# A change to a kernel

A Trainium2 kernel in Tile for eight cores. Each change is traced through the code before it is run; then its result is given, and at the end why.

## The inputs

From the reference program:

~~~python
D_MODEL = 2048
BATCH = 1
SEQ = 256
DEPTH = 2
RET_HEADS = 4
RET_HEAD_DIM = D_MODEL // 8
RET_V_DIM = D_MODEL // 8
RET_W = RET_HEADS * RET_HEAD_DIM
RET_VW = RET_HEADS * RET_V_DIM
RET_CHUNK = 128
ROPE_BASE = 10000.0
LRU_W = D_MODEL // 2
LRU_BLOCKS = 8
LRU_BW = LRU_W // LRU_BLOCKS
LRU_CONV = 4
LRU_C = 8.0
MOBA_HEADS = 16
MOBA_HEAD_DIM = D_MODEL // MOBA_HEADS
MOBA_W = MOBA_HEADS * MOBA_HEAD_DIM
MOBA_BLOCK = 256
MOBA_TOPK = 3
MOBA_QCHUNK = 32
REL_BUCKETS = 32
REL_MAX_DIST = 128
D_FF = 11 * D_MODEL // 4
FFN_CONV = 3
EPS = 1e-6
EV_IN = 3 * RET_W + RET_VW + 2 * LRU_W
EV_CAT = RET_VW + LRU_W
OD_IN = 3 * MOBA_W
kernel_name = "hybrid_retention_rglru_moba_convffn"
_drawn_inputs = setup_float32
def setup_float32(seed: int = 0) -> dict:
    key = jax.random.key(0)
    ks = jax.random.split(key, 24)
    ne = (DEPTH + 1) // 2
    no = DEPTH // 2
    f32 = jnp.float32
    def nrm(k, shape, fan):
        return jax.random.normal(k, shape, f32) * (fan ** -0.5)
    def gain(k, shape):
        return 1.0 + 0.02 * jax.random.normal(k, shape, f32)
    def small(k, shape):
        return 0.01 * jax.random.normal(k, shape, f32)
    u = jax.random.uniform(ks[11], (ne, LRU_W), f32, minval=0.9, maxval=0.999)
    p = u ** (1.0 / LRU_C)
    lam = jnp.log(p) - jnp.log1p(-p)
    return {
        "x": jax.random.normal(ks[0], (BATCH, SEQ, D_MODEL), f32),
        "norm_mix": gain(ks[1], (DEPTH, D_MODEL)),
        "norm_ffn": gain(ks[2], (DEPTH, D_MODEL)),
        "ev_w_in": nrm(ks[3], (ne, D_MODEL, EV_IN), D_MODEL),
        "ret_norm": gain(ks[4], (ne, RET_VW)),
        "lru_conv_w": nrm(ks[5], (ne, LRU_CONV, LRU_W), LRU_CONV),
        "lru_conv_b": small(ks[6], (ne, LRU_W)),
        "lru_w_a": nrm(ks[7], (ne, LRU_BLOCKS, LRU_BW, LRU_BW), LRU_BW),
        "lru_b_a": small(ks[8], (ne, LRU_W)),
        "lru_w_i": nrm(ks[9], (ne, LRU_BLOCKS, LRU_BW, LRU_BW), LRU_BW),
        "lru_b_i": small(ks[10], (ne, LRU_W)),
        "lru_lambda": lam,
        "ev_w_out": nrm(ks[12], (ne, EV_CAT, D_MODEL), EV_CAT),
        "od_w_in": nrm(ks[13], (no, D_MODEL, OD_IN), D_MODEL),
        "q_norm": gain(ks[14], (no, MOBA_HEAD_DIM)),
        "k_norm": gain(ks[15], (no, MOBA_HEAD_DIM)),
        "od_w_out": nrm(ks[16], (no, MOBA_W, D_MODEL), MOBA_W),
        "rel_bias": 0.1 * jax.random.normal(ks[17], (REL_BUCKETS, MOBA_HEADS), f32),
        "ffn_w_up": nrm(ks[18], (DEPTH, D_MODEL, 2 * D_FF), D_MODEL),
        "ffn_conv_w": nrm(ks[19], (DEPTH, FFN_CONV, 2 * D_FF), FFN_CONV),
        "ffn_conv_b": small(ks[20], (DEPTH, 2 * D_FF)),
        "ffn_w_down": nrm(ks[21], (DEPTH, D_FF, D_MODEL), D_FF),
    }
def setup_float32(seed=0):
    import zlib
    import numpy as np
    out = dict(_drawn_inputs(seed))
    spreads = {}
    factors = {'norm_ffn': 2.71,
     'ret_norm': 6.013,
     'lru_conv_b': 2.689,
     'lru_b_a': 64.0,
     'lru_b_i': 54.247,
     'q_norm': 8.0,
     'k_norm': 8.0,
     'rel_bias': 26.333,
     'ffn_conv_b': 5.542}
    for name, (base, spread) in spreads.items():
        noise = np.random.default_rng([zlib.crc32(name.encode()), seed]).standard_normal(out[name].shape)
        drawn = base * np.exp(spread * noise) if base else spread * noise
        out[name] = __import__('jax').numpy.asarray(drawn.astype(out[name].dtype))
    for name, factor in factors.items():
        out[name] = (out[name] * factor).astype(out[name].dtype)
    return out
def setup_inputs():
    return {k: jnp.asarray(v).astype(jnp.bfloat16) for k, v in setup_float32(0).items()}
~~~

## The kernel

This version passes the check below. Parts that the changes do not touch are left out, as marked.

~~~python
import math
import numpy as np
import ml_dtypes
import concourse.bass as bass
from concourse import mybir
BF = mybir.dt.bfloat16
F16 = mybir.dt.float16
F32 = mybir.dt.float32
ALU = mybir.AluOpType
ACT = mybir.ActivationFunctionType
AX = mybir.AxisListType
EPS = 1e-6
NEG = -1e30
ALLC = ("core_a", "core_b", "hbm")
GROUPS = [list(range(8))]
def input_shard_spec():
    return {
        "norm_ffn": (None, ALLC),
        "ev_w_out": (None, None, ALLC),
        "od_w_out": (None, None, ALLC),
        "rel_bias": (None, ALLC),
        "ffn_w_down": (None, None, ALLC),
    }
# ... lines 24 to 48 left out
def kernel(tc, ins, outs):
# ... lines 50 to 59 left out
    rr_d = nc.dram_tensor("rr_scratch", [2, 384], BF)
    pid = nc.partition_id()
    V, S, P, T, SP = nc.vector, nc.scalar, nc.gpsimd, nc.tensor, nc.sync
    import contextlib
    es = contextlib.ExitStack()
    with es:
        cp = es.enter_context(tc.sbuf_pool(name="const", bufs=1))
        wp = es.enter_context(tc.sbuf_pool(name="wts", bufs=1))
# ... lines 68 to 71 left out
        def ct(shape, dt, name):
            return cp.tile(shape, dt, name=name, tag=name)
        def bt(shape, dt, tag):
            return bp.tile(shape, dt, name=tag, tag=tag)
# ... lines 76 to 87 left out
        def wk(shape, dt, tag):
            g_ = groups_.get(tag, tag)
            return sp.tile(shape, dt, name=tag, tag=g_, bufs=nbufs.get(g_, 2))
        def mm_ps(shape, dt=F32):
            return pm.tile(shape, dt, name="mm", tag="mm")
        def ax_ps(shape, dt=F32):
            return pa.tile(shape, dt, name="ax", tag="ax")
        bulk = []
        def bulk_dma(depth=3, **kw):
            ins_ = SP.dma_start(**kw)
            if len(bulk) >= depth:
                tc.add_manual_dep(ins_.ins, bulk[-depth].ins.name,
                                  mybir.DependencyInfo(mybir.DependencyClass.Sync, mybir.DependencyReason.DATA),
                                  reason="pace bulk loads")
            bulk.append(ins_)
            return ins_
        rows = ct([128, 128], BF, "rows")
        V.memset(rows[:], 0.0)
        S.dma_start(out=rows[0:16, :], in_=ins["norm_mix"][0, :].rearrange("(a b) -> a b", b=128))
        xtok = []
        idb = ct([128, 256], BF, "idb")
        S.dma_start(out=idb[:], in_=idb_d[:, :])
# ... lines 110 to 115 left out
        S.dma_start(out=idf[:], in_=idf_d[:, :])
# ... lines 117 to 119 left out
        win_t = [wp.tile([128, 4, 768], BF, name=f"win{q}", tag=f"win{q}") for q in range(4)]
# ... lines 121 to 123 left out
        pcc = ct([128, 257], F32, "pcc")
# ... lines 125 to 155 left out
        for r0, cnt, src in vecs:
# ... lines 157 to 160 left out
        for gv in range(2):
# ... lines 162 to 169 left out
        for r0, cnt, src in vecs2:
# ... lines 171 to 183 left out
        cols = ct([128, 128], F32, "cols")
        tp = ax_ps([128, 128], BF)
        T.transpose(tp[:, 0:16], rows[0:16, :], idb[0:16, 0:16])
        V.tensor_copy(cols[:, 0:16], tp[:, 0:16])
        mhalf = ct([128, 4], F32, "mhalf")
        V.memset(mhalf[:], -0.5)
        def rsq(dst, src, w):
            tmp = wk([128, w], F32, "mx")
            V.tensor_scalar(out=tmp[:], in0=src, scalar1=EPS, scalar2=None, op0=ALU.add)
            P.tensor_tensor(out=dst, in0=tmp[:], in1=mhalf[:, 0:w], op=ALU.pow)
        def rstd_bc(ssq_col, tag):
            rc = wk([128, 1], F32, "rc" + tag[-1])
            rsq(rc[:], ssq_col, 1)
            ps = ax_ps([128, 128])
            T.matmul(ps[:], lhsT=rc[:].to_broadcast([128, 128]), rhs=idf[:], start=True, stop=True)
            rb = wk([128, 128], F32, "rb" + tag[-1])
            S.copy(rb[:], ps[:])
            return rc, rb
        xg0, st0 = [], []
        for n in range(2):
            xg = wp.tile([128, 24, 128], F16, name=f"xg{n}", tag=f"wdn{2 + n}")
            for hb in range(2):
                ps = mm_ps([128, 8, 128], BF)
                for j in range(8):
                    k = 8 * hb + j
                    T.transpose(ps[:, j, :], xtok[n][:, 128 * k:128 * k + 128], idb[:, 0:128])
                V.tensor_tensor(out=xg[:, 8 * hb:8 * hb + 8, :], in0=ps[:],
                                in1=cols[:, 8 * hb:8 * hb + 8].unsqueeze(2).to_broadcast([128, 8, 128]), op=ALU.mult)
            xg0.append(xg)
            junk = bt([128, 2048], BF, "hr11")
            ssq = wk([128, 1], F32, "ssq0")
            S.activation(out=junk[:], in_=xtok[n][:], func=ACT.Square, scale=1.0 / math.sqrt(2048.0), accum_out=ssq[:])
            S.activation(out=ssq[:], in_=ssq[:], func=ACT.Ln, bias=epsc[:])
            S.activation(out=ssq[:], in_=ssq[:], func=ACT.Exp, scale=-0.5)
            ps = ax_ps([128, 128])
            T.matmul(ps[:], lhsT=ssq[:].to_broadcast([128, 128]), rhs=idf[:], start=True, stop=True)
            rb = wk([128, 128], F32, f"rb{n}")
            S.copy(rb[:], ps[:])
            st0.append(rb)
        def C(j):
            return cols[:, j:j + 1]
        def load_out(src, tag):
            t = wp.tile([128, 16, 256], BF, name=tag, tag="wout")
            for q in range(2):
                bulk_dma(out=t[:, 8 * q:8 * q + 8, :], in_=src[1024 * q:1024 * q + 1024, :].rearrange("(k p) c -> p k c", p=128))
            return t
        def load_up(l):
            src = ins["ffn_w_up"][l]
            ts = []
            for q in range(4):
                t = wp.tile([128, 4, 1408], BF, name=f"wup{q}", tag=f"wup{q}")
                for gv in range(2):
                    v = src[512 * q:512 * q + 512, :].rearrange("(k p) c -> p k c", p=128)
                    bulk_dma(out=t[:, :, 640 * gv:640 * gv + 640], in_=v[:, :, bass.ds(pid * 704 + 5632 * gv, 640)])
                    bulk_dma(out=t[:, :, 1280 + 64 * gv:1344 + 64 * gv], in_=v[:, :, bass.ds(pid * 704 + 5632 * gv + 640, 64)])
                ts.append(t)
            return ts
        def load_down(l):
            src = ins["ffn_w_down"][l].rearrange("(R q) c -> R q c", q=704)
            ts = []
            for q in range(4):
                t = wp.tile([128, 2, 6, 256], BF, name=f"wdn{q}", tag=f"wdn{q}")
                for R in range(2):
                    bulk_dma(out=t[:, R, 0:5, :], in_=src[2 * q + R, 0:640, :].rearrange("(j p) c -> p j c", p=128))
                    P.memset(t[64:128, R, 5, :], 0.0)
                    bulk_dma(out=t[0:64, R, 5, :], in_=src[2 * q + R, 640:704, :])
                ts.append(t)
            return ts
        def load_in1():
            src = ins["od_w_in"][0].rearrange("(k p) (g c) -> p k g c", p=128, c=2048)
            ts = []
            for q in range(4):
                t = wp.tile([128, 4, 3, 256], BF, name=f"win1{q}", tag=f"win{q}")
                for g in range(3):
                    bulk_dma(out=t[:, :, g, :], in_=src[:, 4 * q:4 * q + 4, g, bass.ds(pid * 256, 256)])
                ts.append(t)
            return ts
        wout0 = load_out(ins["ev_w_out"][0], "wout0")
        wup_0 = load_up(0)
        def x_pre(n, gcol):
            pay = wk([128, 258], F16, "payx")
            sq = wk([128, 2, 128], BF, "sqx")
            S.activation(out=sq[:], in_=xres[:, n], func=ACT.Square)
            V.tensor_tensor(out=pay[:, 0:256].rearrange("p (a t) -> p a t", a=2), in0=xres[:, n],
                            in1=cols2[:, gcol:gcol + 2].unsqueeze(2).to_broadcast([128, 2, 128]), op=ALU.mult)
            return pay, sq
        def x_send(cc, sem, pre, every):
            pay, sq = pre
            ps = ax_ps([128, 1])
            for j in range(2):
                T.matmul(ps[:], lhsT=sq[:, j, :], rhs=oneb[:, 128:129], start=(j == 0), stop=(j == 1))
            S.copy(pay[:, 256:258].bitcast(F32), ps[:])
            inc = cc.remote_dma_broadcast_einops(every[:].bitcast(F32), pay[:].bitcast(F32), remote_sem=sem, repeat="R p f -> S p R f")
            cc.wait_inc(sem, inc, acquire=[every[:]])
        def adv(g, n=None):
            while n is None or n > 0:
                if next(g, None) is None:
                    return
                n = None if n is None else n - 1
        def x_stats(every, tag):
            s8 = wk([128, 1], F32, "s8")
            V.tensor_reduce(out=s8[:], in_=every[:, :, 256:258].bitcast(F32).rearrange("p r o -> p (r o)"), op=ALU.add, axis=AX.X)
            return rstd_bc(s8[:], tag)
        def bank_mm(ps, lhsT, rhs, first, last):
            T.matmul(ps, lhsT=lhsT, rhs=rhs, start=first, stop=last, skip_group_check=True)
        lru_r = [bt([128, 8, 256], F16, t) for t in ("us", "sgr1")]
        hidA = [bt([128, 3, 128], BF, f"hida{n}") for n in range(2)]
        hidB = [bt([128, 3, 128], BF, f"hidb{n}") for n in range(2)]
        for n in range(2):
            V.memset(hidB[n][64:128, 2, :], 0.0)
        usb, last_gelu = [], []
        def ffn_up(l, n, every, st, cc, sems, recv):
            wup = wup_l[l]
            groups = [[0, 5, 1, 6], [2, 7, 3, 8], [4, 9, 10]]
            hs = [hidA[n], hidB[n]]
            for gi, grp in enumerate(groups):
                ps = mm_ps([128, 4, 128])
                for s, ft in enumerate(grp):
                    for k in range(16):
                        bank_mm(ps[:, s, :], wup[k // 4][:, k % 4, 128 * ft:128 * ft + 128],
                                every[:, k // 2, 128 * (k % 2):128 * (k % 2) + 128], k == 0, k == 15)
                        yield 1
                rb = st[1]
                for s, ft in enumerate(grp):
                    if s % 2 == 0:
                        w_ = min(2, len(grp) - s)
                        V.tensor_tensor(out=usn(n, grp[s:s + w_]), in0=ps[:, s:s + w_, :],
                                        in1=rb[:].unsqueeze(1).to_broadcast([128, w_, 128]), op=ALU.mult)
                cvs = {}
                for s, ft in enumerate(grp):
                    c = wk([128, 128], F32, f"cv{s}")
                    if ft < 5:
                        wc = [5 * (3 * l + k) + ft for k in range(3)]
                        bc = 66 + 5 * l + ft
                    elif ft < 10:
                        wc = [30 + 5 * (3 * l + k) + ft - 5 for k in range(3)]
                        bc = 76 + 5 * l + ft - 5
                    else:
                        wc = [60 + 3 * l + k for k in range(3)]
                        bc = 86 + l
                    sl = slot[ft]
                    o = 128 * n
                    S.activation(out=c[:], in_=usb[0][:, sl, o + 2:o + 130], func=ACT.Identity,
                                 scale=cols2[:, wc[2]:wc[2] + 1], bias=cols2[:, bc:bc + 1])
                    for k in (1, 0):
                        V.scalar_tensor_tensor(out=c[:], in0=usb[0][:, sl, o + k:o + k + 128], scalar=cols2[:, wc[k]:wc[k] + 1],
                                               in1=c[:], op0=ALU.mult, op1=ALU.add)
                    cvs[ft] = c
                for ft in grp:
                    if ft < 5:
                        g = wk([128, 128], F32, "gel")
                        last_gelu[:] = [S.activation(out=g[:], in_=cvs[ft][:], func=ACT.Gelu_apprx_tanh)]
                        V.tensor_tensor(out=hs[ft // 3][:, ft % 3, :], in0=g[:], in1=cvs[ft + 5][:], op=ALU.mult)
                    elif ft == 10:
                        g = wk([128, 128], F32, "gel")
                        last_gelu[:] = [S.activation(out=g[0:64, :], in_=cvs[10][0:64, :], func=ACT.Gelu_apprx_tanh)]
                        vv = wk([64, 128], F32, "vtail")
                        S.copy(vv[:], cvs[10][64:128, :])
                        V.tensor_tensor(out=hs[1][0:64, 2, :], in0=g[0:64, :], in1=vv[:], op=ALU.mult)
                if gi == 1 or gi == 2:
                    i = gi - 1
                    inc = cc.remote_dma_broadcast_einops(recv[i][:], hs[i][:].rearrange("p a t -> p (a t)"), remote_sem=sems[i], repeat="R p f -> S p R f")
                    cc.wait_inc(sems[i], inc, acquire=[recv[i][:]])
        slot = {ft: i for i, ft in enumerate([0, 5, 1, 6, 2, 7, 3, 8, 4, 9, 10])}
        def usn(n, fts):
            s0 = slot[fts[0]]
            return usb[0][:, s0:s0 + len(fts), 2 + 128 * n:130 + 128 * n]
        def ffn_down(l, recv, ps):
            wdn = wdn_l[l]
            first = True
            for i in range(2):
                for R in range(8):
                    for j in range(3):
                        jj = 3 * i + j
                        last = i == 1 and R == 7 and j == 2
                        for f in range(2):
                            bank_mm(ps[:, f, :], wdn[R // 2][:, R % 2, jj, 128 * f:128 * f + 128],
                                    recv[i][:, R, 128 * j:128 * j + 128], first, last)
                            first = False
                            yield 1
        def add_res(n, ps):
            V.tensor_tensor(out=xres[:, n], in0=ps[:], in1=xres[:, n], op=ALU.add)
        wup_l, wdn_l = {0: wup_0}, {}
# ... lines 367 to 371 left out
        with tc.collective(replica_groups=GROUPS, sems=12,
# ... lines 373 to 384 left out
            def project(n, g_):
                for k in range(16):
                    for s in range(2):
                        dst = psB[n][:, s, :] if g_ == 2 else psA[n][:, 2 * g_ + s, :]
                        bank_mm(dst, w0[k][:, 256 * g_ + 128 * s:256 * g_ + 128 * s + 128], xg0[n][:, k, :],
                                k == 0 and s == 0 and g_ != 1, k == 15)
            big = [wp.tile([128, 6, 256], F32, name=f"mix{q}", tag=f"wdn{q}") for q in range(2)]
            aa, tz, t1 = (big[0][:, 2 * i:2 * i + 2, :] for i in range(3))
            uu, trr, x2 = (big[1][:, 2 * i:2 * i + 2, :] for i in range(3))
            rbs = [st0[n][:].unsqueeze(1).to_broadcast([128, 2, 128]) for n in range(2)]
            qk = [wk([128, 2, 2, 128], F16, "qk") for n in range(2)]
            sT = [wk([128, 128], F16, "sT") for n in range(2)]
            xcl, gls, tri = (xg0[i // 2][:, 16 + 4 * (i % 2):20 + 4 * (i % 2), :].rearrange("p (b h) t -> p b (h t)", b=2) for i in range(3))
            project(0, 0)
            project(0, 1)
            cols2 = ct([128, 128], F32, "cols2")
            tp = ax_ps([128, 128], BF)
            T.transpose(tp[:, 0:34], rows[0:34, :], idb[0:34, 0:34])
            V.tensor_copy(cols[:, 16:34], tp[:, 16:34])
            dv = ct([128, 12], F32, "dv")
# ... lines 405 to 407 left out
            V.scalar_tensor_tensor(out=lt[:, 0:2], in0=lam, scalar=-1.0, in1=lam, op0=ALU.mult, op1=ALU.max)
            S.activation(out=lt[:, 2:4], in_=lt[:, 0:2], func=ACT.Exp, scale=-1.0)
            S.activation(out=lt[:, 4:6], in_=lt[:, 2:4], func=ACT.Ln, bias=1.0)
            V.tensor_scalar(out=lt[:, 6:8], in0=lam, scalar1=-1.0, scalar2=0.0, op0=ALU.mult, op1=ALU.max)
            V.tensor_tensor(out=lt[:, 4:6], in0=lt[:, 4:6], in1=lt[:, 6:8], op=ALU.add)
            V.tensor_scalar(out=dv[:, 2:4], in0=lt[:, 4:6], scalar1=-4.0, scalar2=None, op0=ALU.mult)
            V.tensor_scalar(out=dv[:, 4:6], in0=lt[:, 4:6], scalar1=4.0, scalar2=None, op0=ALU.mult)
            dgs = bt([128, 14, 128], F16, "bias")
            V.tensor_tensor(out=dgs[:], in0=idf[:].unsqueeze(1).to_broadcast([128, 14, 128]),
                            in1=cols[:, 18:32].unsqueeze(2).to_broadcast([128, 14, 128]), op=ALU.mult)
            project(1, 0)
            project(1, 1)
            with tc.If(role == 0) as cmp:
                for n in range(2):
                    o = 128 * n
                    qg = wk([128, 2, 2, 128], F16, "qg")
                    for s in range(2):
                        V.tensor_tensor(out=qg[:, s], in0=psA[n][:, 2 * s:2 * s + 2, :], in1=rbs[n], op=ALU.mult)
                    cb2 = trig[:, 0, o:o + 128].unsqueeze(1).to_broadcast([128, 2, 128])
                    sb2 = trig[:, 1, o:o + 128].unsqueeze(1).to_broadcast([128, 2, 128])
                    ta, tb = wk([128, 2, 128], F16, "ta"), wk([128, 2, 128], F16, "tb")
                    for d in range(2):
                        V.tensor_tensor(out=ta[:], in0=qg[:, :, d, :], in1=cb2, op=ALU.mult)
                        V.tensor_tensor(out=tb[:], in0=qg[:, :, 1 - d, :], in1=sb2, op=ALU.mult)
                        V.tensor_tensor(out=qk[n][:, :, d, :], in0=ta[:], in1=tb[:], op=(ALU.add if d else ALU.subtract))
                    sc = ax_ps([128, 128])
                    for j in range(2):
                        T.matmul(sc[:], lhsT=qk[n][:, 1, j, :], rhs=qk[n][:, 0, j, :], start=(j == 0), stop=(j == 1))
                    V.tensor_tensor(out=sT[n][:], in0=sc[:], in1=pcc[:, 0:128], op=ALU.mult)
            with cmp.Else():
                for n in range(2):
                    o = 128 * n
                    V.tensor_tensor(out=xl[:, :, 3 + o:131 + o], in0=psA[n][:, 0:2, :], in1=rbs[n], op=ALU.mult)
                    xcp = ax_ps([128, 2, 128])
                    for b in range(2):
                        T.matmul(xcp[:, b, :], lhsT=dgs[:, 8 + b, :], rhs=oneb[:, 257:385], start=True, stop=False)
                        for k in range(4):
                            T.matmul(xcp[:, b, :], lhsT=dgs[:, 2 * k + b, :], rhs=xl[:, b, o + k:o + k + 128], start=False, stop=(k == 3))
                    V.tensor_copy(xcl[:, :, o:o + 128], xcp[:])
                    V.tensor_tensor(out=gls[:, :, o:o + 128], in0=psA[n][:, 2:4, :], in1=rbs[n], op=ALU.mult)
                    gp = ax_ps([128, 2, 2, 128])
                    for s in range(2):
                        for b in range(2):
                            T.matmul(gp[:, s, b, :], lhsT=dgs[:, 10 + 2 * s + b, :], rhs=oneb[:, 257:385], start=True, stop=False)
                            T.matmul(gp[:, s, b, :], lhsT=lwai[:, s, b, :], rhs=xcl[:, b, o:o + 128], start=False, stop=True)
                    S.activation(out=trr[:, :, o:o + 128], in_=gp[:, 0], func=ACT.Tanh, scale=0.5)
                    S.activation(out=tri[:, :, o:o + 128], in_=gp[:, 1], func=ACT.Tanh, scale=0.5)
                for b in range(2):
                    S.activation(out=aa[:, b, :], in_=trr[:, b, :], func=ACT.Exp, scale=dv[:, 2 + b:3 + b], bias=dv[:, 2 + b:3 + b])
                V.tensor_tensor(out=t1, in0=aa, in1=aa, op=ALU.mult)
                for b in range(2):
                    S.activation(out=tz[:, b, :], in_=trr[:, b, :], func=ACT.Tanh, scale=dv[:, 4 + b:5 + b], bias=dv[:, 4 + b:5 + b])
                V.scalar_tensor_tensor(out=uu, in0=tri, scalar=1.0, in1=xcl, op0=ALU.add, op1=ALU.mult)
                S.activation(out=x2, in_=gls, func=ACT.Square)
                P.tensor_scalar(out=x2, in0=x2, scalar1=0.044715, scalar2=1.0, op0=ALU.mult, op1=ALU.add)
                P.tensor_tensor(out=x2, in0=x2, in1=gls, op=ALU.mult)
                S.activation(out=x2, in_=x2, func=ACT.Tanh, scale=math.sqrt(2.0 / math.pi))
                V.scalar_tensor_tensor(out=t1, in0=t1, scalar=1.0, in1=tz, op0=ALU.add, op1=ALU.mult)
                sq_i = S.activation(out=t1, in_=t1, func=ACT.Sqrt, scale=0.25)
                with tc.issue_after(sq_i.ins):
                    S.preload_act_table_set("exp_and_others")
                V.scalar_tensor_tensor(out=gls, in0=x2, scalar=1.0, in1=gls, op0=ALU.add, op1=ALU.mult)
                V.tensor_tensor(out=uu, in0=uu, in1=t1, op=ALU.mult)
                for b in range(2):
                    V.tensor_tensor_scan(out=hst[:, b, :], data0=aa[:, b, :], data1=uu[:, b, :], initial=0.0, op0=ALU.mult, op1=ALU.add)
                for n in range(2):
                    o = 128 * n
                    V.scalar_tensor_tensor(out=lrp[:, n], in0=hst[:, :, o:o + 128], scalar=0.5, in1=gls[:, :, o:o + 128], op0=ALU.mult, op1=ALU.mult)
            for n in range(2):
                inc = cc.remote_dma_broadcast_einops(lru_r[n][:].bitcast(F32), lrp[:, n].rearrange("p a t -> p (a t)").bitcast(F32),
                                                     remote_sem=sem[10 + n], repeat="R p f -> S p R f")
                cc.wait_inc(sem[10 + n], inc, acquire=[lru_r[n][:]])
            project(0, 2)
            project(1, 2)
            pays = [wk([128, 2, 128], F16, "payc") for n in range(2)]
            with tc.If(role == 0) as cmp:
                vts = []
                for n in range(2):
                    vf = wk([128, 2, 128], F16, "gx")
                    V.tensor_tensor(out=vf[:], in0=psB[n][:], in1=rbs[n], op=ALU.mult)
                    vp = ax_ps([128, 2, 128], F16)
                    for j in range(2):
                        T.transpose(vp[:, j, :], vf[:, j, :], idh[:])
                    vt = wk([128, 2, 128], F16, "vt")
                    V.tensor_copy(vt[:], vp[:])
                    vts.append(vt)
                for n in range(2):
                    vt = vts[n]
                    if n == 0:
                        vz = wk([128, 256], F16, "vz")
                        V.tensor_scalar(out=vz[:], in0=vt[:].rearrange("p a t -> p (a t)"), scalar1=pcc[:, 256:257], scalar2=None, op0=ALU.mult)
                        kt = ax_ps([128, 2, 128], F16)
                        for j in range(2):
                            T.transpose(kt[:, j, :], qk[0][:, 1, j, :], idh[:])
                        kk = wk([128, 2, 128], F16, "kk")
                        S.copy(kk[:], kt[:])
                        sps2 = ax_ps([128, 2, 256])
                        for j in range(2):
                            T.matmul(sps2[:, j, :], lhsT=kk[:, j, :], rhs=vz[:], start=True, stop=True)
                        S.copy(state[:], sps2[:])
                    ret = ax_ps([128, 2, 128])
                    for e in range(2):
                        bank_mm(ret[:, e, :], vt[:, e, :], sT[n][:], e == 0, n == 0)
                    if n == 1:
                        qx = wk([128, 2, 128], F16, "qx")
                        V.tensor_tensor(out=qx[:], in0=qk[1][:, 0], in1=pcc[:, 128:256].unsqueeze(1).to_broadcast([128, 2, 128]), op=ALU.mult)
                        for e in range(2):
                            for j in range(2):
                                bank_mm(ret[:, e, :], state[:, j, 128 * e:128 * e + 128], qx[:, j, :], False, j == 1)
                    sqr = wk([128, 2, 128], BF, "sq2")
                    S.activation(out=sqr[:], in_=ret[:], func=ACT.Square)
                    msb = ax_ps([128, 128])
                    for j in range(2):
                        T.matmul(msb[:], lhsT=oneb[:, 129:257], rhs=sqr[:, j, :], start=(j == 0), stop=(j == 1))
                    rr2 = wk([128, 128], F32, "rr2")
                    if n == 0:
                        S.preload_act_table_set("natural_log_exp_and_others")
                    S.activation(out=rr2[:], in_=msb[:], func=ACT.Ln, bias=epsc[:])
                    S.activation(out=rr2[:], in_=rr2[:], func=ACT.Exp, scale=-0.5)
                    for e in range(2):
                        V.scalar_tensor_tensor(out=pays[n][:, e, :], in0=ret[:, e, :], scalar=dv[:, e:e + 1], in1=rr2[:], op0=ALU.mult, op1=ALU.mult)
            with cmp.Else():
                for n in range(2):
                    gg = wk([128, 2, 128], F16, "ta")
                    V.tensor_tensor(out=gg[:], in0=psB[n][:], in1=rbs[n], op=ALU.mult)
                    th = wk([128, 2, 128], F16, "tb")
                    S.activation(out=th[:], in_=gg[:], func=ACT.Tanh, scale=0.5)
                    V.scalar_tensor_tensor(out=pays[n][:], in0=th[:], scalar=1.0, in1=gg[:], op0=ALU.add, op1=ALU.mult)
            for n in range(2):
                inc = cc.remote_dma_broadcast_einops(cat_r[n][:].bitcast(F32), pays[n][:].rearrange("p a t -> p (a t)").bitcast(F32),
                                                     remote_sem=sem[n], repeat="R p f -> S p R f")
                cc.wait_inc(sem[n], inc, acquire=[cat_r[n][:]])
            tp = ax_ps([128, 128], BF)
            T.transpose(tp[:, 0:96], rows2[0:96, :], idb[0:96, 0:96])
            V.tensor_copy(cols2[:, 0:96], tp[:, 0:96])
            V.tensor_scalar(out=dv[:, 6:7], in0=cols2[:, 94:95], scalar1=128.0 ** -0.5, scalar2=None, op0=ALU.mult)
            xres = bt([128, 2, 2, 128], F32, "xres")
            tp = ax_ps([128, 4, 128], BF)
            for n in range(2):
                for j in range(2):
                    T.transpose(tp[:, 2 * n + j, :], xsl[:, n, 128 * j:128 * j + 128], idb[:, 0:128])
            V.tensor_copy(xres[:].rearrange("p a b t -> p (a b) t"), tp[:])
            wdn_l[0] = load_down(0)
            win1 = load_in1()
            pso = [mm_ps([128, 2, 128]) for n in range(2)]
            for n in range(2):
                for r in range(4):
                    for b in range(2):
                        for f in range(2):
                            bank_mm(pso[n][:, f, :], wout0[:, 8 + 2 * r + b, 128 * f:128 * f + 128], lru_r[n][:, 2 * r + 1, 128 * b:128 * b + 128],
                                    r == 0 and b == 0 and f == 0, False)
            pre = []
            for n in range(2):
# ... lines 561 to 563 left out
                for k in range(8):
                    for f in range(2):
                        bank_mm(pso[n][:, f, :], wout0[:, k, 128 * f:128 * f + 128], rn[:, k // 2, 128 * (k % 2):128 * (k % 2) + 128], False, k == 7)
                add_res(n, pso[n])
                pre.append(x_pre(n, 90))
            for n in range(2):
                x_send(cc, sem[2 + n], pre[n], x_r[n])
            rps = ax_ps([2, 384])
            T.matmul(rps[:], lhsT=rel[:], rhs=oneh[:], start=True, stop=True)
            rrs = wk([2, 384], BF, "pr")
            V.tensor_copy(rrs[:], rps[:])
            SP.dma_start(out=rr_d[:, :], in_=rrs[:])
            U = bt([128, 2, 256], BF, "xsl")
            base = rr_d[:, :]
            SP.dma_start(out=U[:], in_=bass.AP(base.tensor, 0, [[1, 128], [384, 2], [1, 256]]))
            wout1 = load_out(ins["od_w_out"][0], "wout1")
            usb.append(bt([128, 11, 258], F16, "us"))
            V.memset(usb[0][:, :, 0:2], 0.0)
            def up_both(l, cc, sem):
                for n in range(2):
                    st = []
                    g = ffn_up(l, n, x_r[n], st, cc, sem[4 + 2 * n:6 + 2 * n], h_r[n])
                    adv(g, 24)
                    st.extend(x_stats(x_r[n], f"f{n}"))
                    adv(g)
            up_both(0, cc, sem)
            wup_l[1] = load_up(1)
            pre = []
            psd = mm_ps([128, 2, 128])
            adv(ffn_down(0, h_r[0], psd))
            add_res(0, psd)
            pre.append(x_pre(0, 88))
            with tc.issue_after(last_gelu[0].ins):
                S.preload_act_table_set("natural_log_exp_and_others")
            psd = mm_ps([128, 2, 128])
            g = ffn_down(0, h_r[1], psd)
            adv(g, 24)
            x_send(cc, sem[8], pre[0], x2_r[0])
            adv(g, 20)
            tps = ax_ps([128, 2, 256])
            T.matmul(tps[:].rearrange("p h j -> p (h j)"), lhsT=idb[:, 128:256], rhs=U[:].rearrange("p h j -> p (h j)"), start=True, stop=True)
            bias = bt([128, 2, 256], F32, "bias")
            V.tensor_copy(bias[:], tps[:])
            adv(g)
            wdn_l[1] = load_down(1)
            add_res(1, psd)
            pre.append(x_pre(1, 88))
            kT = bt([128, 2, 256], F16, "xl")
            vtok = bt([128, 2, 256], F16, "state")
            att = [{}, {}]
            def in_proj(n):
                ev, a = x2_r[n], att[n]
                a["ps"] = mm_ps([128, 4, 128])
                for s in range(4):
                    for k in range(16):
                        bank_mm(a["ps"][:, s, :], win1[k // 4][:, k % 4, s // 2, 128 * (s % 2):128 * (s % 2) + 128],
                                ev[:, k // 2, 128 * (k % 2):128 * (k % 2) + 128], k == 0, k == 15)
                        yield 1
                a["pv"] = mm_ps([128, 256])
                for k in range(16):
                    T.matmul(a["pv"][:], lhsT=ev[:, k // 2, 128 * (k % 2):128 * (k % 2) + 128], rhs=win1[k // 4][:, k % 4, 2, :],
                             start=(k == 0), stop=(k == 15))
                    yield 1
                    yield 1
                S.activation(out=vtok[:, n, :], in_=a["pv"][:], func=ACT.Copy, scale=a["rc"][:])
            def qk_scale(n):
                a = att[n]
                qs = wk([128, 4, 128], F32, "qs")
                V.tensor_tensor(out=qs[:], in0=a["ps"][:], in1=a["rb"][:].unsqueeze(1).to_broadcast([128, 4, 128]), op=ALU.mult)
                sq = wk([128, 4, 128], BF, "sq4")
                S.activation(out=sq[:], in_=qs[:], func=ACT.Square)
                a.update(qs=qs, sq=sq)
            def qk_norm(n):
                a, o = att[n], 128 * n
                sps = ax_ps([128, 4, 128])
                T.matmul(sps[:].rearrange("p h t -> p (h t)"), lhsT=oneb[:, 0:128], rhs=a["sq"][:].rearrange("p h t -> p (h t)"), start=True, stop=True)
                rq = wk([128, 4, 128], F32, "rq")
                S.activation(out=rq[:], in_=sps[:], func=ACT.Ln, bias=epsc[:])
                S.activation(out=rq[:], in_=rq[:], func=ACT.Exp, scale=-0.5)
                qn = wk([128, 2, 128], F16, "qn")
                qs = a["qs"]
                V.scalar_tensor_tensor(out=qn[:], in0=qs[:, 0:2, :], scalar=dv[:, 6:7], in1=rq[:, 0:2, :], op0=ALU.mult, op1=ALU.mult)
                V.scalar_tensor_tensor(out=kT[:, :, o:o + 128], in0=qs[:, 2:4, :], scalar=cols2[:, 95:96], in1=rq[:, 2:4, :], op0=ALU.mult, op1=ALU.mult)
                a["qn"] = qn
            def scores(n):
                a, L = att[n], 128 * (n + 1)
                lps = mm_ps([128, 2, 256])
                for h in range(2):
                    T.matmul(lps[:, h, 0:L], lhsT=a["qn"][:, h, :], rhs=kT[:, h, 0:L], start=True, stop=True)
                lg = wk([128, 2, 256], F32, "lg")
                V.tensor_tensor(out=lg[:, :, 0:L], in0=lps[:, :, 0:L], in1=bias[:, :, 256 - L:256], op=ALU.add)
                mx = wk([128, 2], F32, "mx")
                V.tensor_reduce(out=mx[:], in_=lg[:, :, 0:L], op=ALU.max, axis=AX.X)
                V.tensor_scalar(out=mx[:], in0=mx[:], scalar1=-1.0, scalar2=None, op0=ALU.mult)
                pr = wk([128, 2, 256], F16, "pr")
                sm = wk([128, 2], F32, "sm")
                for h in range(2):
                    S.activation(out=pr[:, h, 0:L], in_=lg[:, h, 0:L], func=ACT.Exp, bias=mx[:, h:h + 1], accum_out=sm[:, h:h + 1])
                V.reciprocal(sm[:], sm[:])
                dg2 = wk([128, 2, 128], F16, "dg2")
                V.tensor_tensor(out=dg2[:], in0=idf[:].unsqueeze(1).to_broadcast([128, 2, 128]),
                                in1=sm[:].unsqueeze(2).to_broadcast([128, 2, 128]), op=ALU.mult)
                a.update(pr=pr, dg2=dg2)
            def probs(n):
                a = att[n]
                tps2 = ax_ps([128, 2, n + 1, 128])
                for h in range(2):
                    for b in range(n + 1):
                        T.matmul(tps2[:, h, b, :], lhsT=a["pr"][:, h, 128 * b:128 * b + 128], rhs=a["dg2"][:, h, :], start=True, stop=True)
                pT = wk([128, 2, 2, 128], F16, "pT")
                S.copy(pT[:, :, 0:n + 1, :], tps2[:])
                a["pT"] = pT
            def weigh(n):
                a = att[n]
                ops = ax_ps([128, 2, 128])
                for h in range(2):
                    for b in range(n + 1):
                        T.matmul(ops[:, h, :], lhsT=vtok[:, b, 128 * h:128 * h + 128], rhs=a["pT"][:, h, b, :], start=(b == 0), stop=(b == n))
                pay = wk([128, 2, 128], F16, "payc")
                V.tensor_copy(pay[:], ops[:])
                return pay
            def send_att(cc, sem, n, pay):
                inc = cc.remote_dma_broadcast_einops(cat_r[n][:].bitcast(F32), pay[:].rearrange("p h t -> p (h t)").bitcast(F32),
                                                     remote_sem=sem[n], repeat="R p f -> S p R f")
                cc.wait_inc(sem[n], inc, acquire=[cat_r[n][:]])
            g = in_proj(0)
            adv(g, 24)
            x_send(cc, sem[9], pre[1], x2_r[1])
            adv(g, 16)
            att[0]["rc"], att[0]["rb"] = x_stats(x2_r[0], "m0")
            adv(g, 24)
            qk_scale(0)
            adv(g, 24)
            qk_norm(0)
            adv(g)
            g = in_proj(1)
            adv(g, 30)
            scores(0)
            adv(g, 10)
            att[1]["rc"], att[1]["rb"] = x_stats(x2_r[1], "m1")
            adv(g, 24)
            qk_scale(1)
            adv(g, 6)
            probs(0)
        fin = [bt([128, 8, 256], BF, t) for t in ("sgr1", "fin1")]
        with tc.collective(replica_groups=GROUPS, sems=10,
                           shared_outs=[t[:] for t in (*cat_r, *x_r, *h_r[0], *h_r[1], *fin)]) as cc:
            sem = cc.sems
            adv(g, 8)
            send_att(cc, sem, 0, weigh(0))
            adv(g, 10)
            qk_norm(1)
            adv(g)
            scores(1)
            xtk = bt([128, 2, 256], F32, "hst")
            def out_proj(n, ps):
                cr = cat_r[n]
                for k in range(16):
                    for f in range(2):
                        bank_mm(ps[:, f, :], wout1[:, k, 128 * f:128 * f + 128], cr[:, k // 2, 128 * (k % 2):128 * (k % 2) + 128], k == 0 and f == 0, k == 15)
                        yield 1
            def to_token(n):
                xp = ax_ps([128, 2, 128])
                for j in range(2):
                    T.transpose(xp[:, j, :], xres[:, n, j, :], idf[:])
                S.copy(xtk[:, n].rearrange("p (a f) -> p a f", a=2), xp[:])
            pso = mm_ps([128, 2, 128])
            g = out_proj(0, pso)
            adv(g, 28)
            probs(1)
            adv(g)
            add_res(0, pso)
            pre = [x_pre(0, 92)]
# ... lines 737 to 739 left out
            pso = mm_ps([128, 2, 128])
            adv(out_proj(1, pso))
            add_res(1, pso)
            pre.append(x_pre(1, 92))
# ... lines 744 to 772 left out
~~~

## The check

Each version is built for the chip and then run in the instruction-level simulator with its race detector on. The run must end, and the outputs must be finite and agree with the reference within bounds. A version can fail by a data race, a semaphore race, a deadlock, NaN or inf, wrong values, a read of memory that it has not written, or a refusal by the build. The simulator fills memory that was never written with NaN and refuses most reads of bytes that still belong to an earlier tile. Tile gives a tile its slot at its first write; tiles of one tag take their slots in the order in which the code first writes them, while other ready work may be reordered; a deadlock over slots is found when the kernel is built.

## Change 1, to the kernel above

~~~diff
--- before.py
+++ after.py
@@ -224,18 +224,18 @@
             return cols[:, j:j + 1]
         def load_out(src, tag):
             t = wp.tile([128, 16, 256], BF, name=tag, tag="wout")
-            for q in range(2):
-                bulk_dma(out=t[:, 8 * q:8 * q + 8, :], in_=src[1024 * q:1024 * q + 1024, :].rearrange("(k p) c -> p k c", p=128))
+            for q in range(4):
+                bulk_dma(out=t[:, 4 * q:4 * q + 4, :], in_=src[512 * q:512 * q + 512, :].rearrange("(k p) c -> p k c", p=128))
             return t
         def load_up(l):
             src = ins["ffn_w_up"][l]
             ts = []
             for q in range(4):
-                t = wp.tile([128, 4, 1408], BF, name=f"wup{q}", tag=f"wup{q}")
-                for gv in range(2):
-                    v = src[512 * q:512 * q + 512, :].rearrange("(k p) c -> p k c", p=128)
-                    bulk_dma(out=t[:, :, 640 * gv:640 * gv + 640], in_=v[:, :, bass.ds(pid * 704 + 5632 * gv, 640)])
-                    bulk_dma(out=t[:, :, 1280 + 64 * gv:1344 + 64 * gv], in_=v[:, :, bass.ds(pid * 704 + 5632 * gv + 640, 64)])
+                t = wp.tile([128, 4, 2, 704], BF, name=f"wup{q}", tag=f"wup{q}")
+                v = src[512 * q:512 * q + 512, :].rearrange("(k p) (g c) -> p k g c", p=128, g=2)
+                for kk in range(0, 4, 2):
+                    for gv in range(2):
+                        bulk_dma(out=t[:, kk:kk + 2, gv, :], in_=v[:, kk:kk + 2, gv, bass.ds(pid * 704, 704)])
                 ts.append(t)
             return ts
         def load_down(l):
@@ -300,7 +300,8 @@
                 ps = mm_ps([128, 4, 128])
                 for s, ft in enumerate(grp):
                     for k in range(16):
-                        bank_mm(ps[:, s, :], wup[k // 4][:, k % 4, 128 * ft:128 * ft + 128],
+                        w_ = wup[k // 4][:, k % 4]
+                        bank_mm(ps[:, s, :], w_[:, :, 640:704] if ft == 10 else w_[:, ft // 5, 128 * (ft % 5):128 * (ft % 5) + 128],
                                 every[:, k // 2, 128 * (k % 2):128 * (k % 2) + 128], k == 0, k == 15)
                         yield 1
                 rb = st[1]
@@ -430,21 +431,22 @@
                         V.tensor_tensor(out=ta[:], in0=qg[:, :, d, :], in1=cb2, op=ALU.mult)
                         V.tensor_tensor(out=tb[:], in0=qg[:, :, 1 - d, :], in1=sb2, op=ALU.mult)
                         V.tensor_tensor(out=qk[n][:, :, d, :], in0=ta[:], in1=tb[:], op=(ALU.add if d else ALU.subtract))
-                    sc = ax_ps([128, 128])
-                    for j in range(2):
-                        T.matmul(sc[:], lhsT=qk[n][:, 1, j, :], rhs=qk[n][:, 0, j, :], start=(j == 0), stop=(j == 1))
-                    V.tensor_tensor(out=sT[n][:], in0=sc[:], in1=pcc[:, 0:128], op=ALU.mult)
             with cmp.Else():
+                S.preload_act_table_set("exp_and_others")
                 for n in range(2):
                     o = 128 * n
                     V.tensor_tensor(out=xl[:, :, 3 + o:131 + o], in0=psA[n][:, 0:2, :], in1=rbs[n], op=ALU.mult)
+                    V.tensor_tensor(out=gls[:, :, o:o + 128], in0=psA[n][:, 2:4, :], in1=rbs[n], op=ALU.mult)
+                for n in range(2):
+                    o = 128 * n
                     xcp = ax_ps([128, 2, 128])
                     for b in range(2):
                         T.matmul(xcp[:, b, :], lhsT=dgs[:, 8 + b, :], rhs=oneb[:, 257:385], start=True, stop=False)
                         for k in range(4):
                             T.matmul(xcp[:, b, :], lhsT=dgs[:, 2 * k + b, :], rhs=xl[:, b, o + k:o + k + 128], start=False, stop=(k == 3))
                     V.tensor_copy(xcl[:, :, o:o + 128], xcp[:])
-                    V.tensor_tensor(out=gls[:, :, o:o + 128], in0=psA[n][:, 2:4, :], in1=rbs[n], op=ALU.mult)
+                for n in range(2):
+                    o = 128 * n
                     gp = ax_ps([128, 2, 2, 128])
                     for s in range(2):
                         for b in range(2):
@@ -463,9 +465,7 @@
                 P.tensor_tensor(out=x2, in0=x2, in1=gls, op=ALU.mult)
                 S.activation(out=x2, in_=x2, func=ACT.Tanh, scale=math.sqrt(2.0 / math.pi))
                 V.scalar_tensor_tensor(out=t1, in0=t1, scalar=1.0, in1=tz, op0=ALU.add, op1=ALU.mult)
-                sq_i = S.activation(out=t1, in_=t1, func=ACT.Sqrt, scale=0.25)
-                with tc.issue_after(sq_i.ins):
-                    S.preload_act_table_set("exp_and_others")
+                S.activation(out=t1, in_=t1, func=ACT.Sqrt, scale=0.25)
                 V.scalar_tensor_tensor(out=gls, in0=x2, scalar=1.0, in1=gls, op0=ALU.add, op1=ALU.mult)
                 V.tensor_tensor(out=uu, in0=uu, in1=t1, op=ALU.mult)
                 for b in range(2):
@@ -481,6 +481,7 @@
             project(1, 2)
             pays = [wk([128, 2, 128], F16, "payc") for n in range(2)]
             with tc.If(role == 0) as cmp:
+                S.preload_act_table_set("natural_log_exp_and_others")
                 vts = []
                 for n in range(2):
                     vf = wk([128, 2, 128], F16, "gx")
@@ -491,6 +492,11 @@
                     vt = wk([128, 2, 128], F16, "vt")
                     V.tensor_copy(vt[:], vp[:])
                     vts.append(vt)
+                for n in range(2):
+                    sc = ax_ps([128, 128])
+                    for j in range(2):
+                        T.matmul(sc[:], lhsT=qk[n][:, 1, j, :], rhs=qk[n][:, 0, j, :], start=(j == 0), stop=(j == 1))
+                    V.tensor_tensor(out=sT[n][:], in0=sc[:], in1=pcc[:, 0:128], op=ALU.mult)
                 for n in range(2):
                     vt = vts[n]
                     if n == 0:
@@ -520,13 +526,12 @@
                     for j in range(2):
                         T.matmul(msb[:], lhsT=oneb[:, 129:257], rhs=sqr[:, j, :], start=(j == 0), stop=(j == 1))
                     rr2 = wk([128, 128], F32, "rr2")
-                    if n == 0:
-                        S.preload_act_table_set("natural_log_exp_and_others")
                     S.activation(out=rr2[:], in_=msb[:], func=ACT.Ln, bias=epsc[:])
                     S.activation(out=rr2[:], in_=rr2[:], func=ACT.Exp, scale=-0.5)
                     for e in range(2):
                         V.scalar_tensor_tensor(out=pays[n][:, e, :], in0=ret[:, e, :], scalar=dv[:, e:e + 1], in1=rr2[:], op0=ALU.mult, op1=ALU.mult)
             with cmp.Else():
+                S.preload_act_table_set("exp_and_others")
                 for n in range(2):
                     gg = wk([128, 2, 128], F16, "ta")
                     V.tensor_tensor(out=gg[:], in0=psB[n][:], in1=rbs[n], op=ALU.mult)
@@ -599,11 +604,6 @@
             g = ffn_down(0, h_r[1], psd)
             adv(g, 24)
             x_send(cc, sem[8], pre[0], x2_r[0])
-            adv(g, 20)
-            tps = ax_ps([128, 2, 256])
-            T.matmul(tps[:].rearrange("p h j -> p (h j)"), lhsT=idb[:, 128:256], rhs=U[:].rearrange("p h j -> p (h j)"), start=True, stop=True)
-            bias = bt([128, 2, 256], F32, "bias")
-            V.tensor_copy(bias[:], tps[:])
             adv(g)
             wdn_l[1] = load_down(1)
             add_res(1, psd)
@@ -697,7 +697,12 @@
             qk_norm(0)
             adv(g)
             g = in_proj(1)
-            adv(g, 30)
+            adv(g, 26)
+            tps = ax_ps([128, 2, 256])
+            T.matmul(tps[:].rearrange("p h j -> p (h j)"), lhsT=idb[:, 128:256], rhs=U[:].rearrange("p h j -> p (h j)"), start=True, stop=True)
+            bias = bt([128, 2, 256], F32, "bias")
+            V.tensor_copy(bias[:], tps[:])
+            adv(g, 4)
             scores(0)
             adv(g, 10)
             att[1]["rc"], att[1]["rb"] = x_stats(x2_r[1], "m1")
~~~

### Trace

1. Hunks, in order.
 a. `load_out`: four DMAs of 4 k-slices instead of two of 8; tag "wout".
 b. `load_up`: tile [128,4,2,704] instead of [128,4,1408]; four DMAs per tile, split by k pair and by `gv`.
 c. `ffn_up`: stationary operand indexed by (g, column); `ft == 10` takes a three-dim slice; name `w_`.
 d. First If: score matmuls and `sT` writes leave role 0; the Else gains a table preload and splits its n loop in three (psA, xl, gls, xcl, ax banks).
 e. After Sqrt: preload and `issue_after` removed.
 f. Second If: preloads at the head of both branches, the `sc` block added, preload at n == 0 removed.
 g. The `tps`/`bias` block moves from `ffn_down(0, h_r[1])` into `in_proj(1)`; tags "bias", "xsl" and one ax bank.

2. Hunk a. q=0 writes k 0..3 from rows 0..511, q=1 writes 4..7 from 512..1023, q=3 writes 12..15 from 1536..2047. Row 512q + 128k' + p goes to slice 4q + k', exactly where the old form put it. All 16 slices are covered.

3. Pacing. Can more bulk DMAs close a cycle? `tc.add_manual_dep(ins_.ins, bulk[-depth].ins.name, ...)` points three entries back in code order. Slot waits for wout1 are on reads of wout0 (both `pso` loops), whose inputs come from earlier loads and collectives. Every edge points to earlier code; `load_up` keeps 4 DMAs per tile. No cycle arises here.

4. Hunk b. The source row has 2·D_FF = 11264 columns, `ffn_w_up` is absent from `input_shard_spec`, and "g=2" gives c = 5632. Core 7 reads 4928..5631 within g, its last column being the last legal one. The address 5632·gv + 704·pid equals the old one. For kk=0, gv=0 the destination is slices 0,1 of g 0; the last trip is kk=2, gv=1. Four disjoint quarters fill 4·2·704 elements, 11264 bytes per partition, as 4·1408 did. The DMA is partition, 2, 704, with dim 0 as partition and contiguous runs of 1408 bytes.

5. Hunk c, values. Old columns: gate 0..639, value 640..1279, gate tail, value tail. ft=0 reads g 0, 0..127; ft=4 reads g 0, 512..639; ft=5 reads g 1, 0..127; ft=9 reads g 1, 512..639. ft=10 reads g 0 640..703, then g 1 640..703: output partitions 0..63 gate, 64..127 value. The later `g[0:64]` and `cvs[10][64:128]` expect that. `wup[k // 4][:, k % 4]` leaves [128,2,704], so the two index forms fit.

6. Hunk c, legality. Is [128,2,64] with an outer step of 704 legal as a stationary operand? The Trainium skill's SBUF page describes operands as a start address with step/count pairs, with later dims stepping inside the partition, and lists the stationary bf16 operand among measured stepped reads. Here 704 stays inside the row and fits 16 bits; the count is 128. What fast weight load does with two runs of 64 the Trainium skill does not say precisely; it says chunks of 32 may be strided. No printed line forbids the operand. A builder check on the rank of lhsT is the small remaining risk.

7. Name `w_`. The evacuation loop does `w_ = min(2, len(grp) - s)` before each use, inside the same generator. The next group's k loop rebinds it before `bank_mm`. The clash is harmless.

8. Hunk d, Else. First loop: n=0 writes xl 3..130 and gls 0..127; n=1 writes xl 131..258 and gls 128..255. Conv n=0 reads xl 0..130; n=1 reads 128..258. Columns 0..2 are set in omitted lines, untouched. xcl is xg0[0] slices 16..19, gls 20..23, tri xg0[1] 16..19: no overlap with each other, nor with slices 0..15 that `project(.., 2)` still reads. `gp` for n reads `xcl[:, b, o:o + 128]`, now written in the preceding loop. Bank use is now one ax tile per pass, copied out by DVE or ScalarE before reuse; in each tile the b groups run one after another, and clearing bits leaves finished data.

9. Hunk d/f, `sT`. Who writes it before `ret`? The `sc` loop precedes `bank_mm(ret[:, e, :], vt[:, e, :], sT[n][:], ...)` and writes both n whole. Its operands `qk[n][:, 1, j]` and `[:, 0, j]` were filled in the first If on the same role. qk[0] is still read later by `kt`, qk[1] by `qx`, so no qk lifetime grows past its old end.

10. Slots of `sT`. The groups table is omitted. The old code held both sT tiles from the first If until `ret`; now they start later. A tag mate first written ahead of `ret` in the second If, such as vt or vf, would already have had to wait for `ret`, which needs vt. So a sharer there is excluded by the old build, and a shorter life adds no wait. The `sc` ax tiles are drained by the DVE multiply before `kt` needs more; each needs only qk and pcc. This ends without a cycle.

11. Hunks e and f, tables. The Trainium skill's ScalarE page warns that a function missing from the active set gives garbage, but says a back-end pass puts a load before every activation that needs one. First Else: Tanh, Exp and Square fit exp_and_others; Sqrt needs another set, which that pass loads, as no explicit preload for Sqrt existed before either. Second Else begins with exp_and_others before its Tanh. Role 0 loads natural_log_exp_and_others ahead of copy, Square, Ln and Exp; copy is filler in every set and Ln with Exp is that set's purpose. Printed lines between the two Ifs hold no activation. The removed `issue_after` only ordered its preload behind Sqrt; no data depended on it.

12. Hunk g, order. `adv(g, 26)` then `adv(g, 4)` sums to the old 30 before `scores(0)`. `bias` is bound before the first call of `scores`, which reads it as a closure. The DVE copy writes all 512 columns; scores(0) reads `bias[:, :, 128:256]`, scores(1) 0..255. Tile tracks the write before both.

13. Hunk g, memory. U must live longer. "xsl" has no later printed tile; lines 744 on are left out, and a mate there would merely wait for the `tps` read. `tps` is 512 fp32, one bank, between `qk_norm(0)` and `x_stats` for m1; its single start/stop matmul does not touch the open `a["ps"]` bank. "bias" was dgs, last read in the first If. Removing `adv(g, 20)` leaves `adv(g)` draining all 96 trips of `ffn_down`, so `add_res(1, psd)` still sees a finished sum.

14. Forecast. No fault was found. The riskiest new access is the two-run stationary slice `w_[:, :, 640:704]`, closed in value by the [4,2,704] fill of `load_up` and in form by the operand layout; next is the later `sT` write, closed by the `sc` loop ahead of `ret`. The version is expected to pass, with residual doubt over a builder rule on lhsT rank.

Verdict before the run: it passes the check (chance of passing: 86 in 100).

### Result

The version was refused by the build.

~~~text
AssertionError: matmul: the stationary operand (lhsT) lowers to [[5632, 128], [704, 2], [1, 64]], which must be a [K, M] pattern with exactly one free dimension (got 3 dims including the partition dim); slice or rearrange lhsT so its free dims merge (the compiler back end: "RHS AP can only have one free dimension")
~~~

## Trying a fix

Step 6 of the trace named this access and left the builder's rule on lhsT as its residual doubt. The message's [[5632, 128], [704, 2], [1, 64]] is `w_[:, :, 640:704]`: row pitch 4·2·704, two halves 704 apart, 64 columns each. The two tails must lie side by side.

~~~diff
--- before.py
+++ after.py
@@ -232,9 +232,10 @@
             ts = []
             for q in range(4):
-                t = wp.tile([128, 4, 2, 704], BF, name=f"wup{q}", tag=f"wup{q}")
+                t = wp.tile([128, 4, 1408], BF, name=f"wup{q}", tag=f"wup{q}")
                 v = src[512 * q:512 * q + 512, :].rearrange("(k p) (g c) -> p k g c", p=128, g=2)
                 for kk in range(0, 4, 2):
-                    for gv in range(2):
-                        bulk_dma(out=t[:, kk:kk + 2, gv, :], in_=v[:, kk:kk + 2, gv, bass.ds(pid * 704, 704)])
+                    bulk_dma(out=t[:, kk:kk + 2, 0:704], in_=v[:, kk:kk + 2, 0, bass.ds(pid * 704, 704)])
+                    bulk_dma(out=t[:, kk:kk + 2, 768:1408], in_=v[:, kk:kk + 2, 1, bass.ds(pid * 704, 640)])
+                bulk_dma(out=t[:, :, 704:768], in_=v[:, :, 1, bass.ds(pid * 704 + 640, 64)])
                 ts.append(t)
             return ts
@@ -301,6 +302,6 @@
                 for s, ft in enumerate(grp):
                     for k in range(16):
-                        w_ = wup[k // 4][:, k % 4]
-                        bank_mm(ps[:, s, :], w_[:, :, 640:704] if ft == 10 else w_[:, ft // 5, 128 * (ft % 5):128 * (ft % 5) + 128],
+                        c0 = 640 if ft == 10 else 128 * ft + 128 * (ft // 5)
+                        bank_mm(ps[:, s, :], wup[k // 4][:, k % 4, c0:c0 + 128],
                                 every[:, k // 2, 128 * (k % 2):128 * (k % 2) + 128], k == 0, k == 15)
                         yield 1
~~~

Each row now holds gate 0..703, value tail at 704..767, value head at 768..1407, so the start columns 0..512, 768..1280 and 640 each give one run of 128. The five DMAs per tile fill all 1408 columns without overlap, and the tile keeps its 11264 bytes. One more paced DMA per tile still waits only on earlier ones. The remaining risk is a fault in the moved score, table or bias code that the refusal hid. Chance of passing: 86 in 100.

The patched version passed the check.

The run confirms that the refusal is gone and that no second fault shows in this check; the patched version was not run on a chip. The patch cures the fault for the check: `c0:c0 + 128` is one run for all eleven tiles. It gives up part of the relayout: the value half is again loaded as 640 and 64 columns, with five DMAs per tile instead of change 1's four.

## Why change 1 failed

The rule comes from the message: lhsT must have exactly one free dimension. Two free dims of which the inner has step 1 merge only where the outer step equals the inner run's length, and two tails in separate halves of a weight row do not meet that. Before the change, separate tail DMAs at `1280 + 64 * gv` put gate and value tail side by side, so `128 * ft:128 * ft + 128` was one run for the tail tile too.

On a chip. The build refuses this version, so no program exists and nothing reaches a chip.

The trace in hindsight. Step 6 went wrong. It saw the exact pattern, "an outer step of 704", then closed with "No printed line forbids the operand" and left the rank rule as "the small remaining risk". The measured stepped reads that it took from the SBUF page show how the chip addresses such steps; they do not show that the builder accepts two free dims in a weight load. Step 14 repeats this by calling the access closed "in form by the operand layout".

The printed code gave a strong hint: the old `load_up` spent separate 64-column DMAs to put both tails side by side, and every lhsT slice printed in the original kernel has a single free dimension. The exact rule is stated only by the message.

Step 5, on which the patch relies, holds: gate on partitions 0..63, value on 64..127. Step 10 claims too much when it says that a tag mate of `sT` is excluded by the old build. With more than two buffers in the group, `vt` or `vf` could share it without waiting for `ret`, and `groups_` and `nbufs` are left out. That the moved `sT` code builds without a deadlock is shown by the patched version's run. Step 13 miscounts in passing: `adv(g, 24)` still takes 24 of the 96 trips, so the final `adv(g)` drains 72, though its conclusion that the sum is finished holds.

To carry over. When a change relays out weights, write the [step, count] list of every lhsT slice, the odd tail tile included, and check that its free dims merge into one; outside DoubleRow, the builder refuses a stationary operand with two that do not merge.
